# A change to a kernel

A Trainium2 kernel in Tile for eight cores. Each change is traced through the code before it is run; then its result is given, and at the end why.

## The inputs

From the reference program:

~~~python
D_MODEL = 2048
BATCH = 1
SEQ = 512
DEPTH = 1
N_MIXERS = 3
PLE_DIM = 256
D_FF = 4 * D_MODEL
CHUNK = 64
EPS = 1e-6
GLA_HEADS = 4
GLA_DK = D_MODEL // 2 // GLA_HEADS
GLA_DV = D_MODEL // GLA_HEADS
GLA_GATE_RANK = 16
GLA_GATE_NORM = 16.0
HGRN_EXPAND = 128
HGRN_HEADS = D_MODEL // HGRN_EXPAND
HGRN_DK = HGRN_EXPAND
HGRN_DV = D_MODEL // HGRN_HEADS
SSM_EXPAND = 2
SSM_DINNER = SSM_EXPAND * D_MODEL
SSM_HEADDIM = 64
SSM_HEADS = SSM_DINNER // SSM_HEADDIM
SSM_GROUPS = 8
SSM_STATE = 128
SSM_CONV = 4
SSM_CONV_DIM = SSM_DINNER + 2 * SSM_GROUPS * SSM_STATE
N_GLA = len(range(0, DEPTH, N_MIXERS))
N_HGRN = len(range(1, DEPTH, N_MIXERS))
N_SSM = len(range(2, DEPTH, N_MIXERS))
kernel_name = 'hybrid_gla_hgrn2_mamba2_trunk'
~~~

The reference program's inputs, by name, type and shape, before any split over the cores:

~~~text
x: bfloat16 [1, 512, 2048]
p: bfloat16 [1, 1, 512, 256]
norm_mix: bfloat16 [1, 2048]
norm_mlp: bfloat16 [1, 2048]
norm_ple: bfloat16 [1, 2048]
norm_final: bfloat16 [2048]
w_up: bfloat16 [1, 2048, 8192]
w_down: bfloat16 [1, 8192, 2048]
w_ple_proj: bfloat16 [1, 256, 2048]
w_ple_gate: bfloat16 [1, 2048, 2048]
gla_w_in: bfloat16 [1, 2048, 6160]
gla_w_gk2: bfloat16 [1, 16, 1024]
gla_b_gk: bfloat16 [1, 1024]
gla_gn: bfloat16 [1, 512]
gla_w_out: bfloat16 [1, 2048, 2048]
hgrn_lb_logits: bfloat16 [1, 2048]
hgrn_w_in: bfloat16 [0, 2048, 8192]
hgrn_gn: bfloat16 [0, 128]
hgrn_w_out: bfloat16 [0, 2048, 2048]
ssm_w_in: bfloat16 [0, 2048, 10304]
ssm_conv_w: bfloat16 [0, 4, 6144]
ssm_conv_b: bfloat16 [0, 6144]
ssm_dt_bias: bfloat16 [0, 64]
ssm_a_log: bfloat16 [0, 64]
ssm_d: bfloat16 [0, 64]
ssm_norm: bfloat16 [0, 4096]
ssm_w_out: bfloat16 [0, 4096, 2048]
~~~

## The kernel

This version passes the check below.

~~~python
import ml_dtypes
import numpy as np
from concourse import bass, mybir
from concourse.replica_groups import get_cc_xor_peer_info
BF = mybir.dt.bfloat16
F32 = mybir.dt.float32
I32 = mybir.dt.int32
U16 = mybir.dt.uint16
AF = mybir.ActivationFunctionType
OP = mybir.AluOpType
AX = mybir.AxisListType
G = [list(range(8))]
EPS = 1e-6
D = 2048
RC = (2.1893295583298267, -2.1917119826271994, 1.3154334852142027, -0.3130518062062385)
def input_shard_spec():
    c8 = ("core_a", "core_b", "hbm")
    return {
        "norm_mlp": (None, c8),
        "norm_ple": (None, c8),
        "norm_final": (c8,),
        "w_up": (None, None, c8),
        "w_down": (None, c8, None),
        "w_ple_proj": (None, None, c8),
        "w_ple_gate": (None, None, c8),
        "gla_w_gk2": (None, None, c8),
        "gla_b_gk": (None, c8),
        "gla_gn": (None, "hbm"),
        "gla_w_out": (None, None, c8),
    }
def _masks():
    s = np.arange(128)[:, None]
    t = np.arange(128)[None, :]
    out = np.zeros((128, 7, 128), np.float32)
    out[:, 0] = s == t
    for l in range(1, 8):
        same = (s >> l) == (t >> l)
        out[:, min(l, 5)] += same & (((s >> (l - 1)) & 1) == 0) & (((t >> (l - 1)) & 1) == 1)
    return out.reshape(128, 896).astype(ml_dtypes.bfloat16)
def _run(g):
    for _ in g:
        pass
def _mix(a, b, na, nb):
    da = db = False
    while not (da and db):
        for _ in range(na):
            if not da:
                da = next(a, StopIteration) is StopIteration
        for _ in range(nb):
            if not db:
                db = next(b, StopIteration) is StopIteration
def _take(g, n):
    for _ in range(n):
        next(g, None)
def kernel(tc, ins, outs):
    nc = tc.nc
    V, S, PE, PL, SY = nc.vector, nc.scalar, nc.tensor, nc.gpsimd, nc.sync
    out = outs[0]
    pid = SY.partition_id()
    x_in = ins["x"][0]
    w_in = ins["gla_w_in"][0].rearrange("(k p) n -> p k n", p=128)
    def kview(ap):
        return ap.rearrange("(k p) n -> p k n", p=128)
    identf_d = nc.inline_tensor(np.eye(128, dtype=np.float32), name="c_identf")
    ident_d = nc.inline_tensor(np.eye(128).astype(ml_dtypes.bfloat16), name="c_ident")
    masks_d = nc.inline_tensor(_masks(), name="c_masks")
    order = tc.manual_schedule()
    order.__enter__()
    with tc.sbuf_pool(name="per", bufs=1) as per, tc.psum_pool(name="ps", bufs=1) as psp:
        def psb():
            return psp.tile([128, 512], F32, name="big", tag="big", bufs=4)
        def pst(dt=BF):
            return psp.tile([128, 1024 if dt == BF else 512], dt, name="tr", tag="tr", bufs=2)
        def pss():
            return psp.tile([128, 512], F32, name="sm", tag="sm", bufs=2)
        def rsqrt_g(pool, ss, n, scale, nm, res, eps=EPS, parts=None):
            x = pool.tile([128, n], F32, name="nwx_" + nm, bufs=2)
            y = pool.tile([128, n], F32, name="nwy_" + nm, bufs=2)
            h = pool.tile([128, n], F32, name="nwh_" + nm, bufs=2)
            t = pool.tile([128, n], F32, name="nwt_" + nm, bufs=2)
            res.append(y)
            if parts is None:
                V.tensor_scalar(x[:], ss, scale, eps, OP.mult, OP.add)
            else:
                t8 = pool.tile([128, 8], F32, name="nw8_" + nm, bufs=2)
                V.scalar_tensor_tensor(t8[:], ss, scale, parts, OP.mult, OP.add, accum_out=x[:])
            yield
            V.tensor_scalar(y[:].bitcast(I32), x[:].bitcast(I32), -0.5, float(0x5F3759DF), OP.mult, OP.add)
            yield
            if n == 1:
                V.scalar_tensor_tensor(h[:], y[:], x[:], y[:], OP.mult, OP.mult)
            else:
                V.tensor_tensor(h[:], y[:], y[:], OP.mult)
                yield
                V.tensor_tensor(h[:], h[:], x[:], OP.mult)
            yield
            V.tensor_scalar(t[:], h[:], RC[3], RC[2], OP.mult, OP.add)
            yield
            V.tensor_tensor(t[:], t[:], h[:], OP.mult)
            yield
            V.scalar_tensor_tensor(t[:], t[:], RC[1], h[:], OP.add, OP.mult)
            yield
            V.scalar_tensor_tensor(y[:], t[:], RC[0], y[:], OP.add, OP.mult)
            yield
        def wait_for(late, early):
            tc.add_manual_dep(late.ins, early.ins.name, mybir.DependencyInfo(mybir.DependencyClass.Sync, mybir.DependencyReason.DATA),
                              reason="load order")
        wout = per.tile([128, 16, 256], BF, name="wout")
        wup = per.tile([128, 16, 1024], BF, name="wup")
        wple = per.tile([128, 2, 256], BF, name="wple")
        wdnA = per.tile([128, 4, 2048], BF, name="wdnA")
        og_r = per.tile([128, 16, 512], BF, name="og_r")
        hm_r = per.tile([128, 16, 512], BF, name="hm_r")
        at_r = per.tile([128, 1280], BF, name="at_r")
        ss1_r = per.tile([128, 2, 8, 2], F32, name="ss1_r")
        ss2_r = per.tile([128, 2, 8, 2], F32, name="ss2_r")
        ident = per.tile([128, 128], BF, name="ident")
        identf = per.tile([128, 128], F32, name="identf")
        eps8 = per.tile([128, 2, 8], F32, name="eps8")
        one_c = per.tile([128, 1], BF, name="one_c")
        nplc = per.tile([128, 2], F32, name="nplc")
        nv = per.tile([128, 16], F32, name="nv")
        gnh = per.tile([128, 2], F32, name="gnh")
        h1 = per.tile([128, 4, 256], F32, name="h1")
        xo = per.tile([128, 4, 256], BF, name="xo")
        r2 = per.tile([128, 2, 2], F32, name="r2")
        pleh = per.tile([128, 4, 256], F32, name="pleh")
        nfin = per.tile([128, 256], BF, name="nfin")
        nmlp = per.tile([128, 256], BF, name="nmlp")
        nple = per.tile([128, 256], BF, name="nple")
        p1_cm = tc.sbuf_pool(name="p1", bufs=1)
        p1 = p1_cm.__enter__()
        xT = p1.tile([128, 16, 512], BF, name="xT")
        wv = p1.tile([128, 16, 256], BF, name="wv")
        wlr = p1.tile([128, 16, 16], BF, name="wlr")
        wq = p1.tile([128, 16, 128], BF, name="wq")
        wk = p1.tile([128, 16, 128], BF, name="wk")
        wog = p1.tile([128, 16, 256], BF, name="wog")
        pin = p1.tile([128, 4, 256], BF, name="pin")
        wgk = p1.tile([16, 128], BF, name="wgk")
        masks = p1.tile([128, 7, 128], BF, name="masks")
        nrows = p1.tile([16, 128], BF, name="nrows")
        nrow2 = p1.tile([5, 128], BF, name="nrow2")
        ones_f = p1.tile([128, 256], F32, name="ones_f")
        nbgk = p1.tile([128, 1], F32, name="nbgk")
        ssx = p1.tile([128, 4], F32, name="ssx")
        v = p1.tile([128, 4, 256], BF, name="v")
        Rb = p1.tile([128, 512], F32, name="Rb")
        Bc = p1.tile([128, 512], F32, name="Bc")
        kT = p1.tile([128, 512], BF, name="kT")
        qT = p1.tile([128, 512], BF, name="qT")
        og = p1.tile([128, 2, 512], BF, name="og")
        atp = p1.tile([128, 1280], BF, name="atp")
        att = p1.tile([128, 1280], BF, name="att")
        p1a_cm = tc.sbuf_pool(name="p1a", bufs=1)
        p1a = p1a_cm.__enter__()
        xs = [p1a.tile([128, 2048], BF, name=f"xs{t}") if t < 2 else p1.tile([128, 2048], BF, name=f"xs{t}") for t in range(4)]
        pT = xs[2][:, 0:1024].rearrange("p (c t) -> p c t", c=2)
        wu = kview(ins["w_up"][0])
        wd = kview(ins["w_down"][0])
        wg = kview(ins["w_ple_gate"][0])
        S.dma_start(out=nrows[:], in_=ins["norm_mix"][0].rearrange("(k p) -> k p", p=128))
        SY.dma_start(out=ident[:], in_=ident_d[:])
        for tb in range(2):
            SY.dma_start(out=xs[tb][:], in_=x_in[tb * 128:(tb + 1) * 128, :])
        SY.dma_start(out=wlr[:], in_=w_in[:, :, 6144:6160])
        SY.dma_start(out=nrow2[0:2, :], in_=ins["gla_gn"][0].rearrange("(k p) -> k p", p=128))
        SY.dma_start(out=nrow2[2:3, :], in_=ins["gla_b_gk"][:, :])
        SY.dma_start(out=nrow2[3:5, :], in_=ins["norm_ple"][0].rearrange("(k p) -> k p", p=128))
        SY.dma_start(out=identf[:], in_=identf_d[:])
        SY.dma_start(out=wgk[:], in_=ins["gla_w_gk2"][0])
        SY.dma_start(out=wk[:], in_=w_in[:, :, bass.ds(pid * 128 + 1024, 128)])
        SY.dma_start(out=wq[:], in_=w_in[:, :, bass.ds(pid * 128, 128)])
        SY.dma_start(out=wog[:], in_=w_in[:, :, bass.ds(pid * 256 + 4096, 256)])
        SY.dma_start(out=masks[:].rearrange("p l t -> p (l t)"), in_=masks_d[:])
        SY.dma_start(out=wv[:], in_=w_in[:, :, bass.ds(pid * 256 + 2048, 256)])
        big = [SY.dma_start(out=xs[tb][:], in_=x_in[tb * 128:(tb + 1) * 128, :]) for tb in range(2, 4)]
        def load(dst, src, depth=2):
            d = SY.dma_start(out=dst, in_=src)
            if len(big) >= depth:
                wait_for(d, big[-depth])
            big.append(d)
        for j in range(4):
            load(wout[:, 4 * j:4 * j + 4, :], kview(ins["gla_w_out"][0])[:, 4 * j:4 * j + 4, :], 3)
            if j == 1:
                load(xo[:], x_in.rearrange("(b p) d -> p b d", p=128)[:, :, bass.ds(pid * 256, 256)], 3)
        load(nmlp[:], ins["norm_mlp"][0].unsqueeze(0).to_broadcast([128, 256]), 3)
        def load_up(mp):
            for j in range(4):
                load(wup[:, 4 * j:4 * j + 4, mp * 256:(mp + 1) * 256], wu[:, 4 * j:4 * j + 4, mp * 256:(mp + 1) * 256], 3)
        load_up(0)
        load(pin[:], ins["p"][0, 0].rearrange("(b p) d -> p b d", p=128), 3)
        load(wple[:], kview(ins["w_ple_proj"][0]), 3)
        def late_loads(mark):
            first = len(big)
            for mp in range(1, 4):
                load_up(mp)
            for i in range(first, first + 3):
                wait_for(big[i], mark)
            load(nple[:], ins["norm_ple"][0].unsqueeze(0).to_broadcast([128, 256]))
            load(nfin[:], ins["norm_final"][:].unsqueeze(0).to_broadcast([128, 256]))
        wz = p1a.tile([128, 512], BF, name="wz")
        wz2 = p1a.tile([128, 8], BF, name="wz2")
        V.memset(wz[:], 0.0)
        V.memset(one_c[:], 1.0)
        V.memset(eps8[:, 0, :], EPS / 8)
        V.memset(eps8[:, 1, :], EPS / 2)
        V.memset(ones_f[:], 1.0)
        S.activation(wz2[:], wz[:, 0:8], AF.Square)
        dum = per.tile([128, 1], F32, name="dum")
        def table(f):
            S.activation(dum[:], eps8[:, 0, 0:1], f)
        wps = psb()
        for i in range(8):
            PE.matmul(wps[:], wz[:, 0:128], wz[:], start=True, stop=True)
        tp0 = pst()
        PE.transpose(tp0[:, 0:16], nrows[:], ident[0:16, 0:16])
        V.tensor_copy(nv[:], tp0[:, 0:16])
        def vectors2():
            tp = pst()
            PE.transpose(tp[:, 0:5], nrow2[:], ident[0:5, 0:5])
            V.tensor_scalar(nbgk[:], tp[:, 2:3], -1.0, None, OP.mult)
            V.tensor_scalar(gnh[:], tp[:, 0:2], 0.5, None, OP.mult)
            V.tensor_copy(nplc[:], tp[:, 3:5])
        rx = []
        rps_ = {}
        def hsl(h):
            return slice(256 * h, 256 * h + 256)
        def xt_group(tb, k0, n, tp, on_act=False, fill=None):
            ts = slice(tb * 128, (tb + 1) * 128)
            for kk in range(n):
                PE.transpose(tp[:, kk * 128:(kk + 1) * 128], xs[tb][:, (k0 + kk) * 128:(k0 + kk + 1) * 128], ident[:])
            if on_act:
                for kk in range(n):
                    S.activation(xT[:, k0 + kk, ts], tp[:, kk * 128:kk * 128 + 128], AF.Copy, scale=nv[:, k0 + kk:k0 + kk + 1])
            elif fill is None:
                V.tensor_tensor(xT[:, k0:k0 + n, ts], tp[:, 0:n * 128].rearrange("p (k t) -> p k t", t=128),
                                nv[:, k0:k0 + n].unsqueeze(2).to_broadcast([128, n, 128]), OP.mult)
            else:
                for kk in range(n):
                    V.tensor_scalar(xT[:, k0 + kk, ts], tp[:, kk * 128:kk * 128 + 128], nv[:, k0 + kk:k0 + kk + 1], None, OP.mult)
                    next(fill, None)
                _run(fill)
        def psbt():
            return psb()[:].bitcast(BF)
        def xsq(tb):
            S.activation(wdnA[:, 0, :], xs[tb][:], AF.Square, accum_out=ssx[:, tb:tb + 1])
        def rx_g(h):
            return rsqrt_g(p1, ssx[:, 2 * h:2 * h + 2], 2, 1.0 / D, "x", rx)
        vps = {}
        def lr_mm(h):
            lp = pss()
            for u in range(2):
                for k in range(16):
                    PE.matmul(lp[:, u * 16:(u + 1) * 16], xT[:, k, hsl(h)][:, u * 128:u * 128 + 128], wlr[:, k, :], start=(k == 0), stop=(k == 15))
            return lp
        def v_mm(h):
            vps[h] = psb()
            for u in range(2):
                for k in range(16):
                    PE.matmul(vps[h][:, u * 256:(u + 1) * 256], xT[:, k, hsl(h)][:, u * 128:u * 128 + 128], wv[:, k, :], start=(k == 0), stop=(k == 15))
                    if k % 2:
                        yield
        def rb(h):
            rps = pss()
            for u in range(2):
                dg = p1.tile([128, 128], F32, name="dg", bufs=2)
                V.tensor_scalar(dg[:], identf[:], rx[h][:, u:u + 1], None, OP.mult)
                PE.matmul(rps[:, u * 128:(u + 1) * 128], ones_f[:, 0:128], dg[:], start=True, stop=True)
            S.copy(Rb[:, hsl(h)], rps[:, 0:256])
        def v_evac(h, u, on_act):
            if on_act:
                S.activation(v[:, 2 * h + u, :], vps[h][:, u * 256:(u + 1) * 256], AF.Copy, scale=rx[h][:, u:u + 1])
            else:
                V.tensor_scalar(v[:, 2 * h + u, :], vps[h][:, u * 256:(u + 1) * 256], rx[h][:, u:u + 1], None, OP.mult)
        def gk1(h, lp):
            lr = p1.tile([128, 2, 16], BF, name="lr", bufs=2)
            for u in range(2):
                S.activation(lr[:, u, :], lp[:, u * 16:(u + 1) * 16], AF.Copy, scale=rx[h][:, u:u + 1])
            tp = pss()
            tv = tp[:].bitcast(BF)
            for u in range(2):
                PE.transpose(tv[0:16, u * 128:(u + 1) * 128], lr[:, u, :], ident[:])
            lrT = p1.tile([16, 256], BF, name="lrT", bufs=1)
            S.copy(lrT[:], tv[0:16, 0:256])
            return lrT
        def decay_subs0(h):
            hs = hsl(h)
            dt_ = p1b.tile([128, 4, 256], F32, name="dt_", bufs=1)
            e = p1b.tile([128, 4, 256], BF, name="e", bufs=4)
            for i in range(4):
                L = 2 << i
                H = L // 2
                n = 256 // L
                Bv = Bc[:, hs].rearrange("p (n l) -> p n l", l=L)
                dv = dt_[:, i, :].rearrange("p (n l) -> p n l", l=L)
                mid = Bv[:, :, H - 1:H].to_broadcast([128, n, H])
                V.tensor_tensor(dv[:, :, 0:H], Bv[:, :, 0:H], mid, OP.subtract)
                yield
                V.tensor_tensor(dv[:, :, H:L], mid, Bv[:, :, H:L], OP.subtract)
                yield
                E_[h, i + 1] = e[:, i, :]
                if i % 2:
                    S.activation(e[:, i - 1:i + 1, :], dt_[:, i - 1:i + 1, :], AF.Exp, scale=1.0 / 16.0)
        def gk2(h, lrT):
            zp = pss()
            PE.matmul(zp[:, 0:256], wgk[:], lrT[:], start=True, stop=True)
            sp = p1.tile([128, 256], F32, name="sp", bufs=1)
            S.activation(sp[:], zp[:, 0:256], AF.Softplus, bias=nbgk[:], scale=-1.0)
            return sp
        def gk3(h, sp):
            V.tensor_tensor_scan(Bc[:, hsl(h)], ones_f[:], sp[:], 0.0, OP.mult, OP.add)
            nb = p1b.tile([128, 3], F32, name="nb", bufs=2)
            V.tensor_scalar(nb[:, 0:2], Bc[:, 256 * h + 127:256 * h + 256:128], -1.0 / 16.0, None, OP.mult)
            V.tensor_scalar(nb[:, 2:3], Bc[:, 256 * h + 127:256 * h + 128], 1.0 / 16.0, None, OP.mult)
            nb_[h] = nb
        def mm_fm(h, w, j, ps, c):
            for k in range(16):
                PE.matmul(ps[:, c:c + 256], w[:, k, j * 128:(j + 1) * 128], xT[:, k, hsl(h)], start=(k == 0), stop=(k == 15))
                yield
        def og_mm(h, gp):
            for j in range(2):
                yield from mm_fm(h, wog, j, gp, j * 256)
        def kq_evac(h, ps, dst, sc):
            V.scalar_tensor_tensor(dst[:, hsl(h)], ps[:, 0:256], sc, Rb[:, hsl(h)], OP.mult, OP.mult)
        og_ = {}
        def og_gt(h, gp):
            gt = p1b.tile([128, 2, 256], F32, name="gt", bufs=1)
            og_[h] = gt
            V.tensor_tensor(gt[:], gp[:].rearrange("p (j t) -> p j t", j=2), Rb[:, hsl(h)].unsqueeze(1).to_broadcast([128, 2, 256]), OP.mult)
        def og_fin(h):
            gt = og_[h]
            th = p1b.tile([128, 2, 256], F32, name="th", bufs=1)
            S.activation(th[:], gt[:], AF.Tanh, scale=0.5)
            V.scalar_tensor_tensor(og[:, :, hsl(h)], th[:], 1.0, gt[:], OP.add, OP.mult)
        E_ = {}
        nb_ = {}
        def decay1(h):
            hs = hsl(h)
            dt_ = p1b.tile([128, 3, 256], F32, name="dtp", bufs=1)
            e = p1b.tile([128, 4, 256], BF, name="e", bufs=4)
            for i in range(3):
                L = 32 << i
                H = L // 2
                n = 256 // L
                Bv = Bc[:, hs].rearrange("p (n l) -> p n l", l=L)
                dv = dt_[:, i, :].rearrange("p (n l) -> p n l", l=L)
                mid = Bv[:, :, H - 1:H].to_broadcast([128, n, H])
                PL.tensor_tensor(dv[:, :, 0:H], Bv[:, :, 0:H], mid, OP.subtract)
                PL.tensor_tensor(dv[:, :, H:L], mid, Bv[:, :, H:L], OP.subtract)
            for i in range(4):
                E_[h, 5 + i] = e[:, i, :]
            nb = nb_[h]
            B = Bc[:, hs]
            S.activation(e[:, 0:3, :], dt_[:, 0:3, :], AF.Exp, scale=1.0 / 16.0)
            S.activation(e[:, 3, 0:128], B[:, 0:128], AF.Exp, scale=1.0 / 16.0, bias=nb[:, 0:1])
            S.activation(e[:, 3, 128:256], B[:, 128:256], AF.Exp, scale=-1.0 / 16.0, bias=nb[:, 2:3])
            e9 = p1b.tile([128, 256], BF, name=f"e9{h}")
            if h == 0:
                S.activation(e9[:], B, AF.Exp, scale=1.0 / 16.0, bias=nb[:, 1:2])
            else:
                S.activation(e9[:], B, AF.Exp, scale=-1.0 / 16.0)
            E_[h, 9] = e9
        X_ = {}
        def halves(h, l, src, side):
            L = 1 << l
            H = L // 2
            vw = [a.rearrange("p (n l) -> p n l", l=L)[:, :, side * H:(side + 1) * H] for a in (X_[h, l][:], E_[h, l], src[:, hsl(h)])]
            return vw
        def att_k(h):
            for l in range(1, 9):
                X_[h, l] = p1b.tile([128, 256], BF, name="xl", bufs=8)
                a, b, c = halves(h, l, kT, 0)
                PL.tensor_tensor(a, b, c, OP.mult)
            if h == 1:
                X_[9, 0] = p1b.tile([128, 256], BF, name="x9k")
                PL.tensor_tensor(X_[9, 0][:], E_[0, 9][:], kT[:, 0:256], OP.mult)
        def att_g(h):
            hs = hsl(h)
            c0 = 384 * h
            ablk = atp[:, c0:c0 + 256].rearrange("p (b t) -> p b t", b=2)
            def qs(l):
                a, b, c = halves(h, l, qT, 1)
                V.tensor_tensor(a, b, c, OP.mult)
            def keep(pp, m):
                pv = pp[:, 0:256].rearrange("p (b t) -> p b t", b=2)
                mb = masks[:, m:m + 1, :].to_broadcast([128, 2, 128])
                if m == 0:
                    V.tensor_tensor(ablk, pv, mb, OP.mult)
                else:
                    V.copy_predicated(ablk, mb.bitcast(U16), pv)
            pend = None
            for l in range(0, 6):
                lt, rt, off = (kT, qT, 256 * h) if l == 0 else (X_[h, l], X_[h, l], 0)
                pp = pst(F32)
                for b in range(2):
                    o_ = off + b * 128
                    PE.matmul(pp[:, b * 128:(b + 1) * 128], lt[:, o_:o_ + 128], rt[:, o_:o_ + 128], start=True, stop=True)
                if l == 0:
                    qs(1)
                qs(l + 2)
                if pend:
                    keep(*pend)
                pend = (pp, l)
                yield
            x6, x7, x8 = (X_[h, l] for l in (6, 7, 8))
            for b in range(2):
                for q in range(2):
                    o_ = b * 128 + q * 64
                    PE.matmul(pp[64 * q:64 * q + 32, o_ + 32:o_ + 64], x6[:, o_:o_ + 32], x6[:, o_ + 32:o_ + 64], start=True, stop=True)
            qs(8)
            yield
            for b in range(2):
                o_ = b * 128
                PE.matmul(pp[0:64, o_ + 64:o_ + 128], x7[:, o_:o_ + 64], x7[:, o_ + 64:o_ + 128], start=True, stop=True)
            pp8 = pst(F32)
            PE.matmul(pp8[:, 0:128], x8[:, 0:128], x8[:, 128:256], start=True, stop=True)
            S.copy(atp[:, c0 + 256:c0 + 384], pp8[:, 0:128])
            keep(pp, 5)
            yield
            if h == 1:
                x9k = X_[9, 0]
                x9q = p1b.tile([128, 256], BF, name="x9q")
                V.tensor_tensor(x9q[:], E_[1, 9][:], qT[:, 256:512], OP.mult)
                pp = pst(F32)
                for s in range(2):
                    PE.matmul(pp[:, s * 256:(s + 1) * 256], x9k[:, s * 128:(s + 1) * 128], x9q[:], start=True, stop=True)
                S.copy(atp[:, 768:1280], pp[:])
                yield
        def acs(h):
            return slice(0, 384) if h == 0 else slice(384, 1280)
        def send_att(h):
            cs = acs(h)
            for arm in tc.SwitchCoreId([mybir.EngineType.Pool], n=128):
                p = get_cc_xor_peer_info(int(arm.logical), 1)
                cc.remote_dma(at_r[:, cs], atp[:, cs], remote_sem=cc.sems[h], pid=p.peer_pid,
                              routing_id=p.peer_routing_id, dma_engine_mask=p.peer_dma_mask)
                cc.wait_inc(cc.sems[h], bin(p.peer_dma_mask).count("1"), acquire=[at_r[:, cs]])
        def att_sum(h):
            cs = acs(h)
            V.tensor_tensor(att[:, cs], atp[:, cs], at_r[:, cs], OP.add)
        sq_ = {}
        def o_mm(h):
            hs = hsl(h)
            c0 = 384 * h
            ob = p1b.tile([128, 2, 256], BF, name="ob", bufs=1)
            sq = p1b.tile([128, 2, 256], BF, name="sq", bufs=1)
            op = psb()
            sq_[h] = sq, op
            for j in range(2):
                js = slice(j * 128, (j + 1) * 128)
                for u in range(2):
                    tt = 2 * h + u
                    mm = [(v[:, tt, js], att[:, c0 + u * 128:c0 + u * 128 + 128])]
                    if u == 1:
                        mm.append((v[:, tt - 1, js], att[:, c0 + 256:c0 + 384]))
                    if h == 1:
                        for s in range(2):
                            mm.append((v[:, s, js], att[:, 768 + s * 256 + u * 128:768 + s * 256 + u * 128 + 128]))
                    for i, (a, b_) in enumerate(mm):
                        PE.matmul(op[:, j * 256 + u * 128:j * 256 + (u + 1) * 128], a, b_, start=(i == 0), stop=(i == len(mm) - 1))
            for j in range(2):
                V.scalar_tensor_tensor(ob[:, j, :], op[:, j * 256:(j + 1) * 256], gnh[:, j:j + 1], og[:, j, hs], OP.mult, OP.mult)
            inc = cc.remote_dma_broadcast_einops(
                og_r[:].rearrange("p (r c) t -> p r c t", r=8)[:, :, :, hs], ob[:], remote_sem=cc.sems[2 + h], repeat="R p c t -> S p R c t")
            cc.wait_inc(cc.sems[2 + h], inc, acquire=[og_r[:, :, hs]])
        def o_ss(h):
            sq, op = sq_[h]
            S.activation(sq[:].rearrange("p j t -> p (j t)"), op[:], AF.Square)
            yield
            sp_ = pss()
            for u in range(2):
                for j in range(2):
                    PE.matmul(sp_[:, u:u + 1], sq[:, j, u * 128:(u + 1) * 128], one_c[:], start=(j == 0), stop=(j == 1))
            ssb = p1b.tile([128, 2], F32, name="ssb", bufs=2)
            V.tensor_copy(ssb[:], sp_[:, 0:2])
            inc = cc.remote_dma_broadcast_einops(ss1_r[:, h], ssb[:], remote_sem=cc.sems[4 + h], repeat="R p c -> S p R c")
            cc.wait_inc(cc.sems[4 + h], inc, acquire=[ss1_r[:, h]])
        rh = {}
        def rh_g(h):
            sr = per.tile([128, 4, 2], F32, name="sr", bufs=2)
            sv = ss1_r[:, h].rearrange("p (a b) c -> p a b c", b=2)
            V.tensor_tensor(sr[:], sv[:, :, 0, :], sv[:, :, 1, :], OP.add)
            rh[h] = []
            yield from rsqrt_g(per, sr[:].rearrange("p a c -> p (a c)"), 8, 1.0 / 512.0, "h", rh[h])
        hT_ = {}
        def wout_g(h):
            hT = per.tile([128, 2, 256], BF, name="hT", bufs=2)
            ssc = per.tile([128, 2], F32, name="ssc", bufs=2)
            hT_[h] = (hT, ssc)
            tp = pss()
            tpv = tp[:].bitcast(BF)
            def scaled(u, tb):
                hb = per.tile([128, 256], BF, name="hb", bufs=2)
                V.tensor_tensor(hb[:], h1[:, tb, :], nmlp[:], OP.mult)
                jk = per.tile([128, 256], BF, name="jk", bufs=1)
                S.activation(jk[:], h1[:, tb, :], AF.Square, accum_out=ssc[:, u:u + 1])
                return hb
            def turned(u, hb):
                for c in range(2):
                    PE.transpose(tpv[:, c * 256 + u * 128:c * 256 + u * 128 + 128], hb[:, c * 128:(c + 1) * 128], ident[:])
            for u in range(2):
                tb = 2 * h + u
                for hp in range(2):
                    ps = psb()
                    for w in range(2):
                        hd = 2 * hp + w
                        for k in range(4):
                            PE.matmul(ps[:, w * 256:(w + 1) * 256], og_r[:, 4 * hd + k, tb * 128:(tb + 1) * 128], wout[:, 4 * hd + k, :], start=(k == 0), stop=(k == 3))
                            yield
                    if u == 1 and hp == 1:
                        turned(0, hb)
                    for w in range(2):
                        hd = 2 * hp + w
                        V.scalar_tensor_tensor(h1[:, tb, :], ps[:, w * 256:(w + 1) * 256], rh[h][0][:, 2 * hd + u:2 * hd + u + 1],
                                               xo[:, tb, :] if hd == 0 else h1[:, tb, :], OP.mult, OP.add)
                hb = scaled(u, tb)
            yield
            turned(1, hb)
            V.tensor_copy(hT[:].rearrange("p c t -> p (c t)"), tpv[:, 0:512])
        def send_h1(h):
            hT, ssc = hT_[h]
            hs = hsl(h)
            inc = cc.remote_dma_broadcast_einops(
                hm_r[:].rearrange("p (r c) t -> p r c t", r=8)[:, :, :, hs], hT[:], remote_sem=cc.sems[6 + h], repeat="R p c t -> S p R c t")
            cc.wait_inc(cc.sems[6 + h], inc, acquire=[hm_r[:, :, hs]])
            inc = cc.remote_dma_broadcast_einops(ss2_r[:, h], ssc[:], remote_sem=cc.sems[8 + h], repeat="R p c -> S p R c")
            cc.wait_inc(cc.sems[8 + h], inc, acquire=[ss2_r[:, h]])
        def ple_all():
            for c in range(2):
                tp = psbt()
                for tb in range(4):
                    PE.transpose(tp[:, tb * 128:(tb + 1) * 128], pin[:, tb, c * 128:(c + 1) * 128], ident[:])
                S.copy(pT[:, c, :], tp[:, 0:512])
                yield
        def ple_mm():
            for tb in range(4):
                pp = pss()
                for c in range(2):
                    PE.matmul(pp[:, 0:256], pT[:, c, tb * 128:(tb + 1) * 128], wple[:, c, :], start=(c == 0), stop=(c == 1))
                S.activation(pleh[:, tb, :], pp[:, 0:256], AF.Copy, scale=0.5)
                yield
        def up_g(h, mps):
            hs = hsl(h)
            for mp in mps:
                up = psb()
                for u in range(2):
                    m = 2 * mp + u
                    for k in range(16):
                        PE.matmul(up[:, u * 256:(u + 1) * 256], wup[:, k, m * 128:(m + 1) * 128], hm_r[:, k, hs], start=(k == 0), stop=(k == 15))
                        yield
                p2, aT = late
                rl = p2.tile([128, 512], F32, name="rl", bufs=2)
                S.activation(rl[:], up[:], AF.Relu)
                V.tensor_tensor(aT[:, 2 * mp:2 * mp + 2, hs], rl[:].rearrange("p (u t) -> p u t", u=2), up[:].rearrange("p (u t) -> p u t", u=2), OP.mult)
        late = []
        cc_cm = tc.collective(replica_groups=G, shared_outs=[og_r[:], hm_r[:], ss1_r[:], ss2_r[:], at_r[:]], sems=10)
        cc = cc_cm.__enter__()
        xsq(0)
        xsq(1)
        xt_group(0, 0, 8, pst())
        xt_group(0, 8, 8, pst())
        xt_group(1, 0, 8, psbt())
        xt_group(1, 8, 4, psbt(), on_act=True)
        xt_group(1, 12, 4, psbt(), fill=rx_g(0))
        table(AF.Softplus)
        vectors2()
        p1a_cm.__exit__(None, None, None)
        p1b_cm = tc.sbuf_pool(name="p1b", bufs=1, reuse_waits="tile")
        p1b = p1b_cm.__enter__()
        def gates(h, k, between=None):
            lp = lr_mm(h)
            _take(k, 5)
            lrT = gk1(h, lp)
            _take(k, 2)
            sp = gk2(h, lrT)
            if between:
                next(between)
            rb(h)
            table(AF.Exp)
            gk3(h, sp)
            _take(k, 3)
            if between:
                _run(between)
            _run(k)
        def kq_rest(h, kp, r):
            qp = psb()
            _run(mm_fm(h, wq, 0, qp, 0))
            d = decay_subs0(h)
            _take(d, 4)
            kq_evac(h, kp, kT, 1.0)
            if h == 1:
                late_loads(S.copy(dum[:], nb_[1][:, 0:1]))
            _mix(d, r, 1, 1)
            decay1(h)
            att_k(h)
            kq_evac(h, qp, qT, 1.0 / 16.0)
        kp = psb()
        gates(0, mm_fm(0, wk, 0, kp, 0))
        kq_rest(0, kp, iter(()))
        gp = psb()
        go = og_mm(0, gp)
        at = att_g(0)
        _take(go, 3)
        for n in (4, 3, 3, 3, 3, 3, 2, 2):
            _take(at, 1)
            _take(go, n)
        _run(at)
        send_att(0)
        xsq(2)
        _run(go)
        og_gt(0, gp)
        xt_group(2, 0, 8, pst())
        xt_group(2, 8, 8, psbt())
        og_fin(0)
        vm = v_mm(0)
        _take(vm, 8)
        xsq(3)
        v_evac(0, 0, True)
        att_sum(0)
        xt_group(3, 8, 8, pst(), on_act=True)
        xt_group(3, 0, 8, psbt(), fill=rx_g(1))
        _run(vm)
        v_evac(0, 1, True)
        table(AF.Softplus)
        kp = psb()
        k = mm_fm(1, wk, 0, kp, 0)
        _take(k, 5)
        o_mm(0)
        oss = o_ss(0)
        gates(1, k, oss)
        kq_rest(1, kp, rh_g(0))
        vm = v_mm(1)
        w = wout_g(0)
        at = att_g(1)
        pl = ple_all()
        pm = ple_mm()
        _take(w, 9)
        _take(vm, 3)
        for i in range(6):
            _take(at, 1)
            _take(w, 4)
            _take(vm, 1)
            if i in (1, 2):
                _take(pl, 1)
            if i in (3, 4):
                _take(pm, 2)
        _take(at, 1)
        _take(vm, 3)
        _run(w)
        send_h1(0)
        for _ in range(4):
            _take(at, 1)
            _take(vm, 2)
        send_att(1)
        _run(vm)
        v_evac(1, 0, True)
        v_evac(1, 1, True)
        gp = psb()
        go = og_mm(1, gp)
        _run(go)
        att_sum(1)
        og_gt(1, gp)
        og_fin(1)
        u0 = up_g(0, range(4))
        _take(u0, 16)
        o_mm(1)
        oss = o_ss(1)
        next(oss)
        _take(u0, 14)
        _run(oss)
        p1b_cm.__exit__(None, None, None)
        p1_cm.__exit__(None, None, None)
        with tc.sbuf_pool(name="p2", bufs=1, reuse_waits="tile") as p2:
            wdnB = p2.tile([128, 4, 2048], BF, name="wdnB")
            wgate = p2.tile([128, 16, 256], BF, name="wgate")
            aT = p2.tile([128, 8, 512], BF, name="aT")
            a2a_r = [p2.tile([128, 8, 256], BF, name=f"a2a_r{t}") for t in range(4)]
            h2_r = [p2.tile([128, 16, 128], BF, name=f"h2_r{t}") for t in range(4)]
            f_r = [og_r[:, 4 * t:4 * t + 4, :].rearrange("p a (b f) -> p (a b) f", f=256) for t in range(4)]
            ss3_r = p2.tile([128, 4, 8], F32, name="ss3_r")
            ss4_r = p2.tile([128, 4, 8], F32, name="ss4_r")
            late += [p2, aT]
            _take(u0, 34)
            w = wout_g(1)
            _take(w, 1)
            _run(rh_g(1))
            _take(w, 32)
            _take(u0, 16)
            _run(w)
            send_h1(1)
            cc_cm.__exit__(None, None, None)
            _run(u0)
            mark = S.copy(r2[:, 0, :], ss1_r[:, 0, 0, :])
            first = len(big)
            for j in range(4):
                load(wdnA[:, j, :], wd[:, j, :], 2)
            wait_for(big[first], mark)
            for j in range(4):
                load(wdnB[:, j, :], wd[:, 4 + j, :], 2)
            for j in range(2):
                load(wgate[:, 8 * j:8 * j + 8, :], wg[:, 8 * j:8 * j + 8, :], 2)
            for t in range(4):
                PL.memset(f_r[t], 0.0)
            PL.memset(ss4_r[:], 0.0)
            c2_cm = tc.collective(replica_groups=G, shared_outs=[t[:] for t in a2a_r + h2_r] + [og_r[:], ss3_r[:], ss4_r[:]], sems=21)
            c2 = c2_cm.__enter__()
            _run(up_g(1, range(4)))
            r2s = p2.tile([128, 2, 2], F32, name="r2s")
            V.tensor_reduce(r2s[:], ss2_r[:].rearrange("p h r c -> p h c r"), AX.X, OP.add)
            V.tensor_scalar(r2s[:], r2s[:], 1.0 / D, EPS, OP.mult, OP.add)
            V.reciprocal(r2[:], r2s[:])
            h2s = [p2.tile([128, 256], F32, name=f"h2_{t}") for t in range(4)]
            def down(tb):
                ts = slice(tb * 128, (tb + 1) * 128)
                rr = r2[:, tb // 2, tb % 2:tb % 2 + 1]
                ds_ = p2.tile([128, 2048], BF, name="ds_", bufs=2)
                for n in range(4):
                    dp = psb()
                    for k in range(8):
                        w = wdnA[:, k, n * 512:(n + 1) * 512] if k < 4 else wdnB[:, k - 4, n * 512:(n + 1) * 512]
                        PE.matmul(dp[:], aT[:, k, ts], w, start=(k == 0), stop=(k == 7))
                        yield
                    if n % 2:
                        S.activation(ds_[:, n * 512:(n + 1) * 512], dp[:], AF.Copy, scale=rr)
                    else:
                        V.tensor_scalar(ds_[:, n * 512:(n + 1) * 512], dp[:], rr, None, OP.mult)
                inc = c2.remote_dma_broadcast_einops(a2a_r[tb][:], ds_[:].rearrange("p (s f) -> p s f", s=8), remote_sem=c2.sems[5 * tb], rearrange="R p S f -> S p R f")
                c2.wait_inc(c2.sems[5 * tb], inc, acquire=[a2a_r[tb][:]])
            def h2_sum(tb):
                hq = pss()
                for r in range(8):
                    PE.matmul(hq[:, 0:256], ident[:], a2a_r[tb][:, r, :], start=(r == 0), stop=(r == 7))
                V.tensor_tensor(h2s[tb][:], hq[:, 0:256], h1[:, tb, :], OP.add)
                hb = p2.tile([128, 256], BF, name="hb2", bufs=2)
                V.tensor_tensor(hb[:], h2s[tb][:], nple[:], OP.mult)
                jk = p2.tile([128, 256], BF, name="jk2", bufs=2)
                ss3 = p2.tile([128, 1], F32, name="ss3", bufs=2)
                S.activation(jk[:], h2s[tb][:], AF.Square, accum_out=ss3[:])
                yield
                tp = pst()
                for c in range(2):
                    PE.transpose(tp[:, c * 128:(c + 1) * 128], hb[:, c * 128:(c + 1) * 128], ident[:])
                hg = p2.tile([128, 2, 128], BF, name="hg", bufs=2)
                V.tensor_copy(hg[:].rearrange("p c t -> p (c t)"), tp[:, 0:256])
                inc = c2.remote_dma_broadcast_einops(h2_r[tb][:].rearrange("p (r c) t -> p r c t", r=8), hg[:], remote_sem=c2.sems[5 * tb + 1], repeat="R p c t -> S p R c t")
                c2.wait_inc(c2.sems[5 * tb + 1], inc, acquire=[h2_r[tb][:]])
                inc = c2.remote_dma_broadcast_einops(ss3_r[:, tb, :].unsqueeze(2), ss3[:], remote_sem=c2.sems[5 * tb + 2], repeat="R p c -> S p R c")
                c2.wait_inc(c2.sems[5 * tb + 2], inc, acquire=[ss3_r[:, tb, :]])
            def gate_g(tb, gp):
                for i, k in enumerate([2 * r + c for c in range(2) for r in range(8)]):
                    PE.matmul(gp[:, 0:256], h2_r[tb][:, k, :], wgate[:, k, :], start=(i == 0), stop=(i == 15))
                    yield
            def h2_last(part, st={}):
                tb = 3
                if part == 0:
                    st["f"] = [psb(), pss()]
                    for c in range(2):
                        PE.matmul(st["f"][c][:, 0:128], h1[:, tb, c * 128:(c + 1) * 128], identf[:], start=True, stop=False)
                elif part == 1:
                    for c in range(2):
                        for r in range(8):
                            PE.matmul(st["f"][c][:, 0:128], a2a_r[tb][:, r, c * 128:(c + 1) * 128], ident[:], start=False, stop=(r == 7))
                    hg = [p2.tile([128, 128], BF, name=f"hgl{c}") for c in range(2)]
                    sqf = p2.tile([128, 256], BF, name="sqf")
                    st["sq"] = sqf
                    V.tensor_scalar(hg[0][:], st["f"][0][:, 0:128], nplc[:, 0:1], None, OP.mult)
                    S.activation(hg[1][:], st["f"][1][:, 0:128], AF.Copy, scale=nplc[:, 1:2])
                    for c in range(2):
                        sem = c2.sems[(16, 20)[c]]
                        dst = h2_r[tb][:].rearrange("p (r c) t -> p r c t", r=8)[:, :, c, :]
                        inc = c2.remote_dma_broadcast_einops(dst, hg[c][:], remote_sem=sem, repeat="R p t -> S p R t")
                        c2.wait_inc(sem, inc, acquire=[dst])
                    for c in range(2):
                        S.activation(sqf[:, c * 128:(c + 1) * 128], st["f"][c][:, 0:128], AF.Square)
                else:
                    sp_ = pst(F32)
                    for c in range(2):
                        PE.matmul(sp_[:, 0:1], st["sq"][:, c * 128:(c + 1) * 128], one_c[:], start=(c == 0), stop=(c == 1))
                    ss3 = p2.tile([128, 1], F32, name="ss3l")
                    V.tensor_copy(ss3[:], sp_[:, 0:1])
                    inc = c2.remote_dma_broadcast_einops(ss3_r[:, tb, :].unsqueeze(2), ss3[:], remote_sem=c2.sems[5 * tb + 2], repeat="R p c -> S p R c")
                    c2.wait_inc(c2.sems[5 * tb + 2], inc, acquire=[ss3_r[:, tb, :]])
                    hq = pss()
                    for r in range(8):
                        PE.matmul(hq[:, 0:256], ident[:], a2a_r[tb][:, r, :], start=(r == 0), stop=(r == 7))
                    V.tensor_tensor(h2s[tb][:], hq[:, 0:256], h1[:, tb, :], OP.add)
            r3, r4 = {}, {}
            def gate_r(tb):
                r3[tb] = []
                return rsqrt_g(p2, ss3_r[:, tb, :], 1, 4.0 / D, "3", r3[tb], parts=eps8[:, 1, :])
            def gate_post(tb, gp, eng):
                sg = p2.tile([128, 256], F32, name="sg", bufs=2)
                S.activation(sg[:], gp[:, 0:256], AF.Tanh, scale=r3[tb][0][:])
                V.scalar_tensor_tensor(sg[:], sg[:], 1.0, pleh[:, tb, :], OP.add, OP.mult)
                eng.tensor_tensor(sg[:], sg[:], h2s[tb][:], OP.add)
                jk = p2.tile([128, 256], BF, name="jk2", bufs=2)
                S.activation(jk[:], sg[:], AF.Square, accum_out=ss4_r[:, tb, 0:1])
                eng.tensor_tensor(f_r[tb][:, 0, :], sg[:], nfin[:], OP.mult)
            def send_f(tb):
                for arm in tc.SwitchCoreId([mybir.EngineType.Pool], n=128):
                    me = int(arm.logical)
                    r = me % 8
                    if r:
                        p = get_cc_xor_peer_info(me, r)
                        kw = dict(pid=p.peer_pid, routing_id=p.peer_routing_id, dma_engine_mask=p.peer_dma_mask)
                        c2.remote_dma(ss4_r[:, tb, r:r + 1], ss4_r[:, tb, 0:1], remote_sem=c2.sems[5 * tb + 4], **kw)
                        c2.remote_dma(f_r[tb][:, r, :], f_r[tb][:, 0, :], remote_sem=c2.sems[5 * tb + 3], **kw)
                    else:
                        n = sum(bin(get_cc_xor_peer_info(me ^ s, s).peer_dma_mask).count("1") for s in range(1, 8))
                        c2.wait_inc(c2.sems[5 * tb + 4], n, acquire=[ss4_r[:, tb, :]])
                        c2.wait_inc(c2.sems[5 * tb + 3], n, acquire=[f_r[tb]])
            def final_r(tb):
                r4[tb] = []
                return rsqrt_g(p2, ss4_r[:, tb, :], 1, 1.0 / D, "4", r4[tb], parts=eps8[:, 0, :])
            def final(tb):
                res = f_r[tb].rearrange("p r f -> p (r f)")
                for j in range(2):
                    V.tensor_scalar(res[:, j * 1024:(j + 1) * 1024], res[:, j * 1024:(j + 1) * 1024], r4[tb][0][:], None, OP.mult)
                    (SY, S)[j].dma_start(out=out[0, tb * 128:(tb + 1) * 128, j * 1024:(j + 1) * 1024], in_=res[:, j * 1024:(j + 1) * 1024])
            _run(down(0))
            for t in (1, 2, 3):
                g = down(t)
                _take(g, 17)
                if t == 3:
                    _run(final_r(0))
                    final(0)
                s = h2_sum(t - 1)
                next(s)
                _take(g, 5)
                _run(s)
                _run(g)
                if t == 2:
                    _run(gate_r(0))
                    gp = psb()
                    _run(gate_g(0, gp))
                    gate_post(0, gp, PL)
                    send_f(0)
            gp1, gp2, gp3 = psb(), psb(), psb()
            _run(gate_g(1, gp1))
            _mix(gate_r(1), gate_r(2), 1, 1)
            h2_last(0)
            g = gate_g(2, gp2)
            _take(g, 12)
            gate_post(1, gp1, V)
            send_f(1)
            h2_last(1)
            _run(g)
            h2_last(2)
            gate_post(2, gp2, V)
            send_f(2)
            _run(gate_g(3, gp3))
            _mix(final_r(1), gate_r(3), 1, 1)
            _run(final_r(2))
            gate_post(3, gp3, V)
            send_f(3)
            final(1)
            final(2)
            _run(final_r(3))
            final(3)
            c2_cm.__exit__(None, None, None)
    order.__exit__(None, None, None)
~~~

## The check

Each version is built for the chip and then run in the instruction-level simulator with its race detector on. The run must end, and the outputs must be finite and agree with the reference within bounds. A version can fail by a data race, a semaphore race, a deadlock, NaN or inf, wrong values, a read of memory that it has not written, or a refusal by the build. The simulator fills memory that was never written with NaN and refuses most reads of bytes that still belong to an earlier tile. Tile gives a tile its slot at its first write; tiles of one tag take their slots in the order in which the code first writes them, while other ready work may be reordered; a deadlock over slots is found when the kernel is built.

## Change 1, to the kernel above

~~~diff
--- before.py
+++ after.py
@@ -56,7 +56,6 @@
     nc = tc.nc
     V, S, PE, PL, SY = nc.vector, nc.scalar, nc.tensor, nc.gpsimd, nc.sync
     out = outs[0]
-    pid = SY.partition_id()
     x_in = ins["x"][0]
     w_in = ins["gla_w_in"][0].rearrange("(k p) n -> p k n", p=128)
     def kview(ap):
@@ -159,10 +158,13 @@
         wu = kview(ins["w_up"][0])
         wd = kview(ins["w_down"][0])
         wg = kview(ins["w_ple_gate"][0])
+        S.dma_start(out=ident[:], in_=ident_d[:])
         S.dma_start(out=nrows[:], in_=ins["norm_mix"][0].rearrange("(k p) -> k p", p=128))
-        SY.dma_start(out=ident[:], in_=ident_d[:])
         for tb in range(2):
-            SY.dma_start(out=xs[tb][:], in_=x_in[tb * 128:(tb + 1) * 128, :])
+            for o in range(2 - tb):
+                cs_ = slice(o * 1024, 2048 if tb else (o + 1) * 1024)
+                SY.dma_start(out=xs[tb][:, cs_], in_=x_in[tb * 128:(tb + 1) * 128, cs_])
+        pid = SY.partition_id()
         SY.dma_start(out=wlr[:], in_=w_in[:, :, 6144:6160])
         SY.dma_start(out=nrow2[0:2, :], in_=ins["gla_gn"][0].rearrange("(k p) -> k p", p=128))
         SY.dma_start(out=nrow2[2:3, :], in_=ins["gla_b_gk"][:, :])
@@ -210,9 +212,11 @@
         dum = per.tile([128, 1], F32, name="dum")
         def table(f):
             S.activation(dum[:], eps8[:, 0, 0:1], f)
-        wps = psb()
-        for i in range(8):
-            PE.matmul(wps[:], wz[:, 0:128], wz[:], start=True, stop=True)
+        def warm(n, a, w=ident[:]):
+            wps = psb()
+            for _ in range(n):
+                PE.matmul(wps[:], w, a, start=True, stop=True)
+        warm(6, wz[:], wz[:, 0:128])
         tp0 = pst()
         PE.transpose(tp0[:, 0:16], nrows[:], ident[0:16, 0:16])
         V.tensor_copy(nv[:], tp0[:, 0:16])
@@ -565,12 +569,15 @@
         xt_group(1, 12, 4, psbt(), fill=rx_g(0))
         table(AF.Softplus)
         vectors2()
+        warm(3, wz[:])
         p1a_cm.__exit__(None, None, None)
         p1b_cm = tc.sbuf_pool(name="p1b", bufs=1, reuse_waits="tile")
         p1b = p1b_cm.__enter__()
         def gates(h, k, between=None):
             lp = lr_mm(h)
             _take(k, 5)
+            if h == 0:
+                warm(1, xT[:, 0:2, 0:256])
             lrT = gk1(h, lp)
             _take(k, 2)
             sp = gk2(h, lrT)
@@ -676,7 +683,8 @@
             wgate = p2.tile([128, 16, 256], BF, name="wgate")
             aT = p2.tile([128, 8, 512], BF, name="aT")
             a2a_r = [p2.tile([128, 8, 256], BF, name=f"a2a_r{t}") for t in range(4)]
-            h2_r = [p2.tile([128, 16, 128], BF, name=f"h2_r{t}") for t in range(4)]
+            h2_r = [p2.tile([128, 16, 128], BF, name=f"h2_r{t}") for t in range(3)]
+            h2_l = [p2.tile([128, 8, 128], BF, name=f"h2_l{c}") for c in range(2)]
             f_r = [og_r[:, 4 * t:4 * t + 4, :].rearrange("p a (b f) -> p (a b) f", f=256) for t in range(4)]
             ss3_r = p2.tile([128, 4, 8], F32, name="ss3_r")
             ss4_r = p2.tile([128, 4, 8], F32, name="ss4_r")
@@ -703,7 +711,7 @@
             for t in range(4):
                 PL.memset(f_r[t], 0.0)
             PL.memset(ss4_r[:], 0.0)
-            c2_cm = tc.collective(replica_groups=G, shared_outs=[t[:] for t in a2a_r + h2_r] + [og_r[:], ss3_r[:], ss4_r[:]], sems=21)
+            c2_cm = tc.collective(replica_groups=G, shared_outs=[t[:] for t in a2a_r + h2_r + h2_l] + [og_r[:], ss3_r[:], ss4_r[:]], sems=21)
             c2 = c2_cm.__enter__()
             _run(up_g(1, range(4)))
             r2s = p2.tile([128, 2, 2], F32, name="r2s")
@@ -715,16 +723,16 @@
                 ts = slice(tb * 128, (tb + 1) * 128)
                 rr = r2[:, tb // 2, tb % 2:tb % 2 + 1]
                 ds_ = p2.tile([128, 2048], BF, name="ds_", bufs=2)
-                for n in range(4):
+                for n, (o, m) in enumerate([(0, 512), (512, 512), (1024, 512)] + ([(1536, 512)] if tb < 3 else [(1536, 256), (1792, 256)])):
                     dp = psb()
                     for k in range(8):
-                        w = wdnA[:, k, n * 512:(n + 1) * 512] if k < 4 else wdnB[:, k - 4, n * 512:(n + 1) * 512]
-                        PE.matmul(dp[:], aT[:, k, ts], w, start=(k == 0), stop=(k == 7))
+                        w = wdnA[:, k, o:o + m] if k < 4 else wdnB[:, k - 4, o:o + m]
+                        PE.matmul(dp[:, 0:m], aT[:, k, ts], w, start=(k == 0), stop=(k == 7))
                         yield
                     if n % 2:
-                        S.activation(ds_[:, n * 512:(n + 1) * 512], dp[:], AF.Copy, scale=rr)
+                        S.activation(ds_[:, o:o + m], dp[:, 0:m], AF.Copy, scale=rr)
                     else:
-                        V.tensor_scalar(ds_[:, n * 512:(n + 1) * 512], dp[:], rr, None, OP.mult)
+                        V.tensor_scalar(ds_[:, o:o + m], dp[:, 0:m], rr, None, OP.mult)
                 inc = c2.remote_dma_broadcast_einops(a2a_r[tb][:], ds_[:].rearrange("p (s f) -> p s f", s=8), remote_sem=c2.sems[5 * tb], rearrange="R p S f -> S p R f")
                 c2.wait_inc(c2.sems[5 * tb], inc, acquire=[a2a_r[tb][:]])
             def h2_sum(tb):
@@ -749,7 +757,7 @@
                 c2.wait_inc(c2.sems[5 * tb + 2], inc, acquire=[ss3_r[:, tb, :]])
             def gate_g(tb, gp):
                 for i, k in enumerate([2 * r + c for c in range(2) for r in range(8)]):
-                    PE.matmul(gp[:, 0:256], h2_r[tb][:, k, :], wgate[:, k, :], start=(i == 0), stop=(i == 15))
+                    PE.matmul(gp[:, 0:256], h2_r[tb][:, k, :] if tb < 3 else h2_l[k % 2][:, k // 2, :], wgate[:, k, :], start=(i == 0), stop=(i == 15))
                     yield
             def h2_last(part, st={}):
                 tb = 3
@@ -768,7 +776,7 @@
                     S.activation(hg[1][:], st["f"][1][:, 0:128], AF.Copy, scale=nplc[:, 1:2])
                     for c in range(2):
                         sem = c2.sems[(16, 20)[c]]
-                        dst = h2_r[tb][:].rearrange("p (r c) t -> p r c t", r=8)[:, :, c, :]
+                        dst = h2_l[c][:]
                         inc = c2.remote_dma_broadcast_einops(dst, hg[c][:], remote_sem=sem, repeat="R p t -> S p R t")
                         c2.wait_inc(sem, inc, acquire=[dst])
                     for c in range(2):
@@ -789,11 +797,14 @@
             def gate_r(tb):
                 r3[tb] = []
                 return rsqrt_g(p2, ss3_r[:, tb, :], 1, 4.0 / D, "3", r3[tb], parts=eps8[:, 1, :])
-            def gate_post(tb, gp, eng):
+            def gate_post(tb, gp, eng, gaps=iter(()), after=iter(())):
                 sg = p2.tile([128, 256], F32, name="sg", bufs=2)
                 S.activation(sg[:], gp[:, 0:256], AF.Tanh, scale=r3[tb][0][:])
                 V.scalar_tensor_tensor(sg[:], sg[:], 1.0, pleh[:, tb, :], OP.add, OP.mult)
+                _take(gaps, 1)
                 eng.tensor_tensor(sg[:], sg[:], h2s[tb][:], OP.add)
+                _take(gaps, 1)
+                _run(after)
                 jk = p2.tile([128, 256], BF, name="jk2", bufs=2)
                 S.activation(jk[:], sg[:], AF.Square, accum_out=ss4_r[:, tb, 0:1])
                 eng.tensor_tensor(f_r[tb][:, 0, :], sg[:], nfin[:], OP.mult)
@@ -841,22 +852,25 @@
             _mix(gate_r(1), gate_r(2), 1, 1)
             h2_last(0)
             g = gate_g(2, gp2)
-            _take(g, 12)
+            _take(g, 9)
             gate_post(1, gp1, V)
-            send_f(1)
             h2_last(1)
             _run(g)
             h2_last(2)
-            gate_post(2, gp2, V)
+            send_f(1)
+            gate_post(2, gp2, V, after=gate_r(3))
             send_f(2)
             _run(gate_g(3, gp3))
-            _mix(final_r(1), gate_r(3), 1, 1)
-            _run(final_r(2))
-            gate_post(3, gp3, V)
+            c = final_r(1)
+            _take(c, 3)
+            gate_post(3, gp3, V, gaps=c)
             send_f(3)
+            _run(c)
             final(1)
+            c, d = final_r(2), final_r(3)
+            _take(c, 4)
+            _mix(c, d, 1, 1)
             final(2)
-            _run(final_r(3))
             final(3)
             c2_cm.__exit__(None, None, None)
     order.__exit__(None, None, None)
~~~

### Trace

1. The hunks in order.
 - `pid = SY.partition_id()` moves below the first `xs` loads.
 - `ident` loads on the Scalar queue; `xs[0]` loads in two halves and `xs[1]` in one piece.
 - `warm` replaces the inline eight matmuls (tag `big`, 4 slots), with two new calls: `warm(3, wz[:])` and, for h 0, `warm(1, xT[:, 0:2, 0:256])`.
 - `h2_r[3]` becomes `h2_l[0..1]`, each [128, 8, 128], listed in `shared_outs`, read in `gate_g`, written in `h2_last(1)`.
 - `down(3)` has five column pieces.
 - `gate_post` gains `gaps` and `after`.
 - The tail is reordered: `send_f(1)` later, `gate_r(3)` inside `gate_post(2)`, `final_r(1)` split, `final_r(2)` and `final_r(3)` mixed.

2. Is `pid` used before its new place? Its first use is `w_in[:, :, bass.ds(pid * 128 + 1024, 128)]` in the `wk` load, below the moved line. The loads of `wlr`, `nrow2`, `identf` and `wgk` do not use it. The order holds.

3. Are `xs[0]` and `xs[1]` fully written? For tb 0, `range(2)` gives o = 0: `slice(0, 1024)`, and o = 1: `slice(1024, 2048)`. For tb 1, `range(1)` gives o = 0: `slice(0, 2048)`. All 2048 columns of both tiles are covered. `xsq(0)` reads all of `xs[0]`, so it depends on two DMAs; Tile tracks both writes to the tile. `ident` has one writer under the same name; the first reader is the `nrows` transpose, traced later.

4. `warm` operands. `warm(6, wz[:], wz[:, 0:128])` gives stationary [128, 128] and moving [128, 512], output [128, 512] fp32: exactly one 2 KiB bank. The default `w=ident[:]` is evaluated at the def, after `ident` exists. `wz` is memset before. `warm(3, wz[:])` is emitted before `p1a_cm.__exit__`, so the pool is still open when `wz` is read, and that read is recorded before anything in `p1b` takes the bytes.

5. `warm(1, xT[:, 0:2, 0:256])`: are the bytes written? The slice is k 0 and 1, tokens 0..255, that is ts of tb 0 and tb 1. `xt_group(0, 0, 8, ...)` and `xt_group(1, 0, 8, ...)` write both. The moving view has 2 x 256 = 512 columns in two runs, against a flat [128, 512] output. Does the ranks' difference matter? Partitions agree at 128 and the column counts agree at 512, within the bank limit that the Trainium skill states for one matmul. Whether the builder insists on equal ranks is not printed; the hardware walks a multi-dimension pattern per operand. This stays as a residual doubt.

6. Slots of `big`. First writes run: warm(6), three `psbt` tiles for tb 1, then warm(3), which takes the fifth place and reuses the first slot, whose only accessors are PE matmuls. Then `kp` is first written by `_take(k, 5)`, then warm(1), then `qp`. Their slots were held by `psbt` tiles whose Scalar or Vector readers are already issued and depend on nothing later. No cycle forms. The warm tiles are never read, so they hold no slot beyond their matmuls.

7. `h2_l`. The old index was `h2_r[3][:, 2r+c, :]`. The new one is `h2_l[k % 2][:, k // 2, :]`; k = 0 gives c 0, r 0; k = 2 gives c 0, r 1; k = 15 gives c 1, r 7. The broadcast `"R p t -> S p R t"` into `h2_l[c][:]` has p 128, R 8, t 128, the same shape as the old strided destination. Semaphores 16 and 20 each still take one broadcast. Both tiles are in `shared_outs`, and names `h2_l0` and `h2_l1` give separate tags. Bytes: 2 x 2048 replace 4096, so no growth. Does any path still index `h2_r[3]`? `h2_sum` runs only for t-1 = 0, 1, 2, and `gate_g` switches at `tb < 3`. None remains.

8. `down(3)`. Pieces (0,512), (512,512), (1024,512), (1536,256), (1792,256) end at 2048. Piece n = 3 goes to Scalar, n = 4 to Vector. Each is a fresh `psb()` with start at k 0 and stop at k 7, reading only `dp[:, 0:m]`, which was written. The generator has 40 yields; `_take(g, 17)`, `_take(g, 5)`, then `_run(g)` finishes all, so the send after the loop is still issued. Five tiles over four slots: each is evacuated right after its eight matmuls, so the fifth can enter.

9. PSUM in the tail. `big` live tiles: gp1, `st["f"][0]`, gp2, then gp3: four slots. Cutting gate 2 at 9 matmuls leaves 7 for `_run(g)`, around `h2_last(1)`, which accumulates into other banks. The Trainium skill's zero region is the bank written, so the open groups do not clear each other.

10. Is `gate_r(3)` too early? `after=gate_r(3)` builds the generator at the call, sets `r3[3]`, and runs inside `gate_post(2)`. It reads `ss3_r[:, 3, :]`, whose send and `wait_inc(..., acquire=[ss3_r[:, tb, :]])` are in `h2_last(2)`, traced before. Its y tile is the fourth of tag `nwy_3` (2 slots): it takes y1's slot, and y1's last read is the Tanh of `gate_post(1)`, already issued. y2 sits in the other slot and was read by the Tanh just before.

11. Could moving `send_f(1)` hang the cores? Pool order on every core is now: `hg` broadcasts and waits on 16 and 20, `ss3` on 17, then `send_f(1)` on 9 and 8, then `send_f(2)`. Every wait names increments that peers send at the same or an earlier place. The Vector wait in `gate_r(3)` needs only sem 17's broadcast, which precedes `send_f(2)` and needs nothing from `gate_post(2)`. `f_r[1]` and `ss4_r[:, 1, 0:1]` are written in `gate_post(1)`, still ahead of `send_f(1)`.

12. The final generators. `c = final_r(1)`, three steps (x, y, h), starts after `send_f(1)`; two more steps go in as `gaps` of `gate_post(3)`; `_run(c)` ends it before `final(1)`. The default iterators are empty, so the other calls add nothing. `final_r(2)` and `final_r(3)` then use tags `_4` with two slots: y2 takes y0's slot, read by `final(0)`; y3 takes y1's, read by `final(1)`. `c` has written x, y, h and t before `d` starts, so first writes keep order, all on Vector. `final_r(3)` follows `send_f(3)`.

13. Weighing. No fault was found. The riskiest new access is the early read of `ss3_r[:, 3, :]`, closed by the `wait_inc` with `acquire` in `h2_last(2)`. The doubt left is the two-run moving operand in `warm(1, ...)`, where the counts match. The forecast is that the version passes.

Verdict before the run: it passes the check (chance of passing: 88 in 100).

### Result

The version passed the check.

## Why change 1 passed

A near version read memory that it had not written, or went out of bounds:

~~~text
concourse.bass_interp.WorkerFailure: Worker process crashed during simulation: 1 (exit code 1), 2 (exit code 1), 3 (exit code 1), 4 (exit code 1), 5 (exit code 1), 6 (exit code 1), 7 (exit code 1), 8 (exit code 1)
Worker 1 raised RuntimeError: Attempt to read data for sbuf tensor xT_128 (id: 29) accessed memory that's partially uninitialized
(The other workers' errors are in this exception's `raised`, and on stderr.)
~~~

From that version to this one:

~~~diff
--- before.py
+++ after.py
@@ -213,9 +213,9 @@
         def table(f):
             S.activation(dum[:], eps8[:, 0, 0:1], f)
-        def warm(n, a):
+        def warm(n, a, w=ident[:]):
             wps = psb()
             for _ in range(n):
-                PE.matmul(wps[:], a[:, 0:128], a, start=True, stop=True)
-        warm(6, wz[:])
+                PE.matmul(wps[:], w, a, start=True, stop=True)
+        warm(6, wz[:], wz[:, 0:128])
         tp0 = pst()
         PE.transpose(tp0[:, 0:16], nrows[:], ident[0:16, 0:16])
@@ -578,5 +578,5 @@
             _take(k, 5)
             if h == 0:
-                warm(1, xT[:, 0, :])
+                warm(1, xT[:, 0:2, 0:256])
             lrT = gk1(h, lp)
             _take(k, 2)
~~~

The place most easily broken is the added warm-up inside `gates(0, ...)`, because `xT` is only half filled there. `xT` is [128, 16, 512]. Before `gates(0, mm_fm(0, wk, 0, kp, 0))` the calls `xt_group(0, ...)` and `xt_group(1, ...)` write all 16 k at tokens 0 to 255. Tokens 256 to 511 come from `xt_group(2, ...)` and `xt_group(3, ...)`, issued only after `send_att(0)`.

The near version called `warm(1, xT[:, 0, :])`, which reads k 0 at tokens 0 to 511. Half of that was unwritten, and the message names it: "sbuf tensor xT_128 ... partially uninitialized".

Here `warm(1, xT[:, 0:2, 0:256])` also takes 512 columns, but as two runs of 256 (k 0 and k 1, tokens 0 to 255), all of which the two earlier token blocks have written. The stationary operand no longer comes from `a[:, 0:128]`; the default `w=ident[:]` supplies 128 columns loaded at the start, so the three-dimensional `a` needs no slicing. The deciding rule, that a plain matmul's read of unwritten SBUF is refused, is the check's and shows in the message. The result `wps` is never read, so no value depends on it.

On a chip. No chip run of this version is shown, and a pass in the simulator leaves that open.

The trace in hindsight. The forecast was right. Step 5 decided it: it limits the read to tokens 0..255 and names `xt_group(0, 0, 8, ...)` and `xt_group(1, 0, 8, ...)`, which write k 0 and 1 there.

Step 6 counts its slots correctly. The printed calls for tb 1 use `psbt()` three times, for (0, 8), (8, 4) and (12, 4), so with warm(6) that makes four and `warm(3, wz[:])` takes the fifth place. Step 11 is false where it lists waits in Pool's order: `wait_inc` as called here only declares a count and holds no engine by itself, and later accesses of its `acquire` buffers wait for that count. Its conclusion stands, because the sends keep their order and the read of `ss3_r[:, 3, :]` in `gate_r(3)` waits only for the count on semaphore 17.

The run settles step 5's doubt: the builder took the two-run moving operand against the flat `wps[:]`. Step 5 left that rule as a guess, since no builder line is printed.

To carry over. When a dummy matmul is added to keep the PE busy, check that every column of its moving operand has been written at that point of the issue order, even though its product is never read.
